# A change to a kernel

A Trainium2 kernel in raw Bass. Each change is traced through the code before it is run; then its result is given, and at the end why.

## The inputs

From the reference program:

~~~python
D_MODEL = 1024
BATCH = 1
SEQ = 256
DEPTH = 1
N_ATTN_HEADS = 8
ATTN_HEAD_DIM = 64
ATTN_WIDTH = N_ATTN_HEADS * ATTN_HEAD_DIM
MOBA_BLOCK = 256
MOBA_TOPK = 3
Q_BLOCK = 128
GMLP_GROUPS = 8
GMLP_GROUP_DIM = 64
GMLP_WIDTH = GMLP_GROUPS * GMLP_GROUP_DIM
GMLP_CHUNK = 128
IN_SPLITS = (ATTN_WIDTH, 2 * ATTN_WIDTH, 3 * ATTN_WIDTH,
             3 * ATTN_WIDTH + GMLP_WIDTH, 3 * ATTN_WIDTH + 2 * GMLP_WIDTH,
             3 * ATTN_WIDTH + 2 * GMLP_WIDTH + D_MODEL)
IN_COLS = 3 * ATTN_WIDTH + 2 * GMLP_WIDTH + 2 * D_MODEL
PEER_HEADS = 8
PEER_N_KEYS = 128
PEER_N_EXPERTS = PEER_N_KEYS * PEER_N_KEYS
PEER_QUERY_DIM = 256
PEER_HALF = PEER_QUERY_DIM // 2
PEER_TOPK = 16
PEER_TOKEN_BLOCK = 128
ALPHA = float((2.0 * DEPTH) ** 0.25)
BETA = float((8.0 * DEPTH) ** -0.25)
LN_EPS = 1e-5
kernel_name = 'moba_gmlp_peer_deepnorm_adaln_block'
_drawn_inputs = setup_inputs
def setup_inputs(seed: int = 0) -> dict:
    key = jax.random.key(seed)
    ks = jax.random.split(key, 24)
    L, D = DEPTH, D_MODEL
    nrm = lambda k, shape, s: jax.random.normal(k, shape, jnp.float32) * s
    return {
        'x': nrm(ks[0], (BATCH, SEQ, D), 1.0),
        'c': nrm(ks[1], (BATCH, D), 1.0),
        'w_cond': nrm(ks[2], (L, D, 6 * D), 0.2 * D ** -0.5),
        'b_cond': nrm(ks[3], (L, 6 * D), 0.01),
        'w_in': nrm(ks[4], (L, D, IN_COLS), D ** -0.5),
        'w_attn_up': nrm(ks[5], (L, ATTN_WIDTH, D), ATTN_WIDTH ** -0.5),
        'w_gmlp_up': nrm(ks[6], (L, GMLP_WIDTH, D), GMLP_WIDTH ** -0.5),
        'w_out': nrm(ks[7], (L, D, D), BETA * D ** -0.5),
        'sgu_ln_g': 1.0 + nrm(ks[8], (L, GMLP_GROUPS, GMLP_GROUP_DIM), 0.02),
        'sgu_ln_b': nrm(ks[9], (L, GMLP_GROUPS, GMLP_GROUP_DIM), 0.02),
        'w_spatial': nrm(ks[10], (L, GMLP_GROUPS, GMLP_CHUNK, GMLP_CHUNK), 0.5 * GMLP_CHUNK ** -0.5),
        'b_spatial': 1.0 + nrm(ks[11], (L, GMLP_GROUPS, GMLP_CHUNK), 0.02),
        'ln1_g': 1.0 + nrm(ks[12], (L, D), 0.02),
        'ln1_b': nrm(ks[13], (L, D), 0.02),
        'w_peer_q': nrm(ks[14], (L, D, PEER_HEADS * PEER_QUERY_DIM), D ** -0.5),
        'peer_sub_keys': nrm(ks[15], (L, PEER_HEADS, 2, PEER_N_KEYS, PEER_HALF), PEER_HALF ** -0.5),
        'peer_u': nrm(ks[16], (L, PEER_N_EXPERTS, D), D ** -0.5),
        'peer_v': nrm(ks[17], (L, PEER_N_EXPERTS, D), BETA),
        'ln2_g': 1.0 + nrm(ks[18], (L, D), 0.02),
        'ln2_b': nrm(ks[19], (L, D), 0.02),
    }
def setup_inputs(seed=0):
    import zlib
    import numpy as np
    out = dict(_drawn_inputs(seed))
    spreads = {}
    factors = {'sgu_ln_g': 15.884,
     'sgu_ln_b': 17.181,
     'b_spatial': 3.417,
     'ln2_g': 24.55,
     'ln2_b': 23.992}
    for name, (base, spread) in spreads.items():
        noise = np.random.default_rng([zlib.crc32(name.encode()), seed]).standard_normal(out[name].shape)
        drawn = base * np.exp(spread * noise) if base else spread * noise
        out[name] = __import__('jax').numpy.asarray(drawn.astype(out[name].dtype))
    for name, factor in factors.items():
        out[name] = (out[name] * factor).astype(out[name].dtype)
    return out
~~~

## The kernel

This version passes the check below. Parts that the changes do not touch are left out, as marked.

~~~python
from contextlib import ExitStack
import concourse.bass as bass
from concourse import mybir
F32 = mybir.dt.float32
I32 = mybir.dt.int32
U32 = mybir.dt.uint32
ALU = mybir.AluOpType
ACT = mybir.ActivationFunctionType
AX_X = mybir.AxisListType.X
P = 128
SEQ = 256
D = 1024
TILES = SEQ // P
KC = D // P
HEADS = 8
HD = 64
WIDTH = HEADS * HD
WC = WIDTH // P
BLK = 512
SLOTS = 4
PAIRS = TILES * HEADS
NKEYS = 128
TOPK = 16
GROUP = 8
SHIFT, MASK = 4, TOPK - 1
ALPHA = 2.0 ** 0.25
EPS = 1e-5
LOWEST = -3.0e38
FAR = -1.0e30
STREAM = [("c", 0), ("c", 1), ("c", 2), ("c", 3), ("in", 0), ("in", 1), ("c", 4), ("in", 2), ("c", 5), ("c", 6),
          ("in", 3), ("c", 7), ("in", 4), ("c", 8), ("in", 5), ("c", 9), ("in", 6), ("c", 10), ("in", 7), ("c", 11),
          ("in", 8), ("ua", 0), ("ug", 0), ("o", 0), ("o", 1)]
SLOT = {b: n % SLOTS for n, b in enumerate(STREAM)}
TURN = {b: n // SLOTS for n, b in enumerate(STREAM)}
IN_Q, IN_K, IN_V, IN_GU, IN_GV, IN_GA, IN_GG = 0, 1, 2, 3, 4, 5, 7
PIECES = 18
TE_ROWS = {0: 2, 1: 2, 2: 2, 3: 1}
DVE_ROWS = (1, 3, 5)
PE_ROWS = tuple(e for e in range(GROUP) if e not in DVE_ROWS)
GT1, SH2, SC2, GT2 = range(4)
LN_G, LN_B = 0, 1
UROW, VROW, ROWS = 4, 12, 16
def build(nc, x, c, w_cond, b_cond, w_in, w_attn_up, w_gmlp_up, w_out, sgu_ln_g, sgu_ln_b,
          w_spatial, b_spatial, ln1_g, ln1_b, w_peer_q, peer_sub_keys, peer_u, peer_v, ln2_g, ln2_b, out):
    with ExitStack() as ctx:
        def sb(name, shape, dt=F32):
            return ctx.enter_context(nc.sbuf_tensor(name, shape, dt))
        def sem(name):
            return ctx.enter_context(nc.semaphore(name))
        x_sb = sb("x_sb", [P, TILES, D])
        h_sb = sb("h_sb", [P, TILES, D])
        hT = sb("hT", [P, KC, SEQ])
        wpq = sb("wpq", [P, HEADS * KC * 256])
        small = sb("small", [P, 3 * 1024])
# ... lines 55 to 58 left out
        ring = sb("ring", [P, ROWS * D])
        ident = sb("ident", [P, P])
        ones = sb("ones", [P, P])
        zero_tile = sb("zero_tile", [P, P])
        c_col = sb("c_col", [P, 3, KC])
        mod1 = sb("mod1", [P, 2, KC])
# ... lines 65 to 82 left out
        EARLY = 6
# ... lines 84 to 87 left out
        cacc = ln2[:, 0, :].rearrange("p (a n) -> p a n", a=2)
# ... lines 89 to 118 left out
        idx = small[:, 2870:2902].bitcast(U32)
        def row(first, e):
            r = (first + e) % ROWS
            return ring[:, r * D:(r + 1) * D]
        u_ring = [row(UROW, e) for e in range(GROUP)]
        v_ring = [row(VROW, e) for e in range(GROUP)]
        def slot(b):
            return ring[:, SLOT[b] * KC * BLK:(SLOT[b] + 1) * KC * BLK]
        bank = [ctx.enter_context(nc.psum_tensor(f"bank{i}", [P, BLK], F32)) for i in range(8)]
        PIECE_BANKS = (0, 1)
        SCORE_BANKS = (2, 3)
        TURN_BANK, GATE_BANK, ATTN_BANK, COND_BANK = 4, 5, 6, 7
        UP_BANKS = ((0, 1, 4, 5), (4, 5, 2, 3))
        OUT_BANKS = ((2, 3), (4, 5))
        XT_BANKS, HT_BANKS = (2, 3, 4, 5), (6, 7)
        WT_BANKS = (2, 3, 4, 5, 6, 2)
        Q_BANK, QT_BANK = 0, 1
        ACC_BANKS = ((2, 3), (4, 5))
        x_in = sem("x_in")
        c_in = sem("c_in")
        bcond_in = [sem(f"bcond_in{i}") for i in range(2)]
        keys_in = sem("keys_in")
        spat_in = sem("spat_in")
        sgu_in = sem("sgu_in")
        b_spat_in = sem("b_spat_in")
        w_arrived = [sem(f"w_arrived{i}") for i in range(SLOTS)]
        c_first = {n: sem(f"c{n}_first") for n in (2, 3)}
        in0_first = sem("in0_first")
        ln1_in = sem("ln1_in")
        ln2_in = sem("ln2_in")
        wpq_in = [sem(f"wpq_in{i}") for i in range(2)]
        u_in = [sem(f"u_in{i}") for i in range(GROUP)]
        v_in = [sem(f"v_in{i}") for i in range(GROUP)]
        out_stored = sem("out_stored")
        consts = sem("consts")
        spat_masked = sem("spat_masked")
        dve_step = sem("dve_step")
# ... lines 156 to 160 left out
        cacc_ready = sem("cacc_ready")
        cond_sum = sem("cond_sum")
        cond_saved = sem("cond_saved")
        xT_ready = sem("xT_ready")
        mod1_ready = sem("mod1_ready")
        wT_ready = sem("wT_ready")
        wT_saved = sem("wT_saved")
        hT_saved_act = sem("hT_saved_act")
        hT_saved_dve = sem("hT_saved_dve")
        h2T_ready = sem("h2T_ready")
        h2T_saved = sem("h2T_saved")
        piece_ready = sem("piece_ready")
# ... lines 173 to 209 left out
        def hold(engine, turn, s, value):
            engine.wait_ge(s, value)
            engine.sem_inc(turn, 1)
        block = ctx.enter_context(nc.Block())
        @block.sync
        def _(sp):
            w_of = {
                "c": w_cond[0].rearrange("(p k) n -> p k n", k=KC),
                "in": w_in[0].rearrange("(k p) n -> p k n", p=P),
                "o": w_out[0].rearrange("(k p) n -> p k n", p=P),
            }
            up_of = {"ua": w_attn_up[0].rearrange("(k p) n -> p k n", p=P),
                     "ug": w_gmlp_up[0].rearrange("(k p) n -> p k n", p=P)}
            sp.dma_start(x_sb[:], x[0].rearrange("(t p) d -> p t d", p=P)).then_inc(x_in, 16)
            for n, b in enumerate(STREAM):
                kind, i = b
                if n >= SLOTS:
                    old, j = STREAM[n - SLOTS]
                    if old == "c":
                        sp.wait_ge(cacc_ready, j + 1)
                        if j in TE_ROWS:
                            sp.wait_ge(cond_sum, j + 1)
                    elif old == "in":
                        sp.wait_ge(piece_ready, 2 * j + 2)
                    else:
                        sp.wait_ge(up_ready, KC)
                if kind in up_of:
                    sp.dma_start(slot(b).rearrange("p (k n) -> p k n", k=WC), up_of[kind]).then_inc(w_arrived[SLOT[b]], 16)
                else:
                    dst, src = slot(b).rearrange("p (k n) -> p k n", k=KC), w_of[kind][:, :, i * BLK:(i + 1) * BLK]
                    if b in (("c", 2), ("c", 3)):
                        sp.dma_start(dst[:, 0:KC // 2, :], src[:, 0:KC // 2, :]).then_inc(c_first[i], 16)
                        dst, src = dst[:, KC // 2:KC, :], src[:, KC // 2:KC, :]
                    if b == ("in", 0):
                        sp.dma_start(dst[:, :, 0:SEQ], src[:, :, 0:SEQ]).then_inc(in0_first, 16)
                        dst, src = dst[:, :, SEQ:BLK], src[:, :, SEQ:BLK]
                    sp.dma_start(dst, src).then_inc(w_arrived[SLOT[b]], 16)
                if b == ("c", 4):
                    sp.dma_start(cond[:].rearrange("p a n -> p (a n)"),
                                 b_cond[0:1, 2 * D:6 * D].broadcast_to([P, 4 * D])).then_inc(bcond_in[1], 16)
                if b == ("c", 10):
                    sp.dma_start(ln1[:, LN_G, :], ln1_g[0:1, :].broadcast_to([P, D])).then_inc(ln1_in, 16)
                    sp.dma_start(ln1[:, LN_B, :], ln1_b[0:1, :].broadcast_to([P, D])).then_inc(ln1_in, 16)
            wq_of = w_peer_q[0].rearrange("(k p) n -> p k n", p=P)
            for h in range(HEADS):
                if h == 0:
                    sp.wait_ge(attn_ready, HEADS)
                    sp.wait_ge(gate_saved, 2)
                if h >= EARLY:
                    sp.wait_ge(merged, 4 * (h - EARLY + 1))
                sp.dma_start(wpq[:, h * KC * 256:(h + 1) * KC * 256].rearrange("p (k n) -> p k n", k=KC),
                             wq_of[:, :, h * 256:(h + 1) * 256]).then_inc(wpq_in[int(h >= EARLY)], 16)
            sp.wait_ge(cond_sum, 12)
            sp.dma_start(ln2[:, LN_G, :], ln2_g[0:1, :].broadcast_to([P, D])).then_inc(ln2_in, 16)
            sp.dma_start(ln2[:, LN_B, :], ln2_b[0:1, :].broadcast_to([P, D])).then_inc(ln2_in, 16)
            for t in range(TILES):
                for i in range(2):
                    sp.wait_ge(out_ready, 2 * t + i + 1)
                    cols = slice(i * BLK, (i + 1) * BLK)
                    sp.dma_start(out[0, t * P:(t + 1) * P, cols], h_sb[:, t, cols]).then_inc(out_stored, 16)
            sp.wait_ge(out_stored, 16 * 2 * TILES)
        @block.gpsimd
        def _(pool):
            nc.gpsimd.memset(ones[:], 1.0).then_inc(consts, 1)
            nc.gpsimd.memset(eps[:], EPS).then_inc(consts, 1)
            nc.gpsimd.memset(ident[:], 0.0).then_inc(consts, 1)
# ... lines 276 to 294 left out
                def gather(table, dst, e, k, landed):
                    nc.gpsimd.indirect_dma_start(
                        out=dst[e], out_offset=None, in_=table[0],
                        in_offset=bass.IndirectOffsetOnAxis(ap=idx[:, k:k + 1], axis=0)).then_inc(landed[e], 16)
# ... lines 299 to 313 left out
        def _(act):
            act.dma_start(c_col[:, 0, :], c[0].rearrange("(p k) -> p k", k=KC)).then_inc(c_in, 16)
            act.dma_start(b1, b_cond[0, 0:2 * D].rearrange("(k n) -> k n", n=P)).then_inc(bcond_in[0], 16)
            act.wait_ge(c_in, 16)
            nc.scalar.activation(c_col[:, 1, :], c_col[:, 0, :], ACT.Tanh, scale=0.5).then_inc(silu_tanh, 1)
            def root(n):
                act.wait_ge(var_ready, n + 1)
                nc.scalar.activation(std[:, n, 0:1], moments[:, n, 1:2], ACT.Sqrt, bias=eps[:]).then_inc(std_ready, 1)
            act.wait_ge(consts, 2)
            root(0)
            root(1)
            def save_wT(n):
                act.wait_ge(wT_ready, n + 1)
                dst = spatT[:, 4 * n:4 * n + 4, :] if n < 2 else keysT[:, 4 * n - 8:4 * n - 4, :]
                nc.scalar.activation(dst.rearrange("p g t -> p (g t)"), bank[WT_BANKS[n]][:], ACT.Copy).then_inc(wT_saved, 1)
            act.wait_ge(xT_ready, 1)
            act.wait_ge(mod1_ready, 2)
            for r in (0, 2):
                for m in range(2):
                    k = 2 * r + m
                    nc.scalar.activation(hT[:, k, :], bank[XT_BANKS[r]][:, m * SEQ:(m + 1) * SEQ], ACT.Identity,
                                         scale=mod1[:, 1, k:k + 1], bias=mod1[:, 0, k:k + 1]).then_inc(hT_saved_act, 1)
            act.dma_start(spat_nat, w_spatial[0].rearrange("g t s -> t g s")).then_inc(spat_in, 16)
            act.dma_start(keys_nat, peer_sub_keys[0].rearrange("h c n d -> n (h c) d")).then_inc(keys_in, 16)
            for i in range(2):
                act.dma_start(b_spat[i * HD:(i + 1) * HD, :, :], b_spatial[0].rearrange("(c a) t -> a c t", a=2)[i:i + 1]
                              .broadcast_to([HD, WC, P])).then_inc(b_spat_in, 16)
            for i, v in enumerate((sgu_ln_g, sgu_ln_b)):
                act.dma_start(sgu_gb[:, i, :], v[0:1].rearrange("a g d -> a (g d)").broadcast_to([P, WIDTH])).then_inc(sgu_in, 16)
            def save_h2T(t):
                act.wait_ge(h2T_ready, t + 1)
                for r in range(2):
                    nc.scalar.activation(hT[:, 4 * r:4 * r + 4, t * P:(t + 1) * P],
                                         bank[HT_BANKS[r]][:].rearrange("p (k n) -> p k n", n=P), ACT.Copy).then_inc(h2T_saved, 1)
            def piece(n):
                b, half = n // 2, n % 2
                act.wait_ge(piece_ready, n + 1)
                src = bank[PIECE_BANKS[n % 2]][:]
                two = slice(2 * half, 2 * half + 2)
                if b == IN_Q:
                    ins = nc.scalar.activation(qT[:, two, :].rearrange("p c t -> p (c t)"), src, ACT.Copy, scale=HD ** -0.5)
                elif b == IN_K:
                    ins = nc.scalar.activation(kT[:, two, :].rearrange("p c t -> p (c t)"), src, ACT.Copy)
                elif b == IN_V:
                    ins = nc.scalar.activation(v_sb[:, half, :], src, ACT.Copy)
                elif b == IN_GU:
                    ins = nc.scalar.activation(uT[:, two, :].rearrange("p c t -> p (c t)"), src, ACT.Gelu)
                elif b == IN_GV:
                    ins = nc.scalar.activation(gv[:, half, :], src, ACT.Gelu)
                else:
                    which = int(b >= IN_GG)
                    first = 4 * (b - (IN_GG if which else IN_GA)) + 2 * half
                    ins = nc.scalar.activation(gates_v[:, :, first:first + 2, which, :],
                                               src.rearrange("p (c t n) -> p t c n", c=2, t=TILES), ACT.Tanh, scale=0.5)
                ins.then_inc(piece_saved, 1)
            for n in range(2 * IN_GA):
# ... lines 370 to 373 left out
                if n == 5:
                    for m in range(2, 6):
                        save_wT(m)
            act.wait_ge(gvar_ready, 1)
            nc.scalar.activation(gst[:, 2, :], gst[:, 1, :], ACT.Sqrt, bias=eps[:], scale=1.0 / HD).then_inc(gstd_ready, 1)
            for j in range(HEADS + 2):
                if j < HEADS:
                    for t in range(TILES):
                        act.wait_ge(max_ready, 2 * j + t + 1)
                        cols = slice(0, P) if t == 0 else slice(P, 3 * P)
                        nc.scalar.activation(probs[:, j % 2, cols], probs[:, j % 2, cols], ACT.Exp, bias=amax[:, j, t:t + 1],
# ... lines 385 to 387 left out
                if 1 <= j <= HEADS:
                    act.wait_ge(turned, j)
                    if j >= 3:
                        act.wait_ge(attn_ready, j - 2)
                    nc.scalar.activation(probsT[:, (j - 1) % 2, :], bank[TURN_BANK][:, 0:3 * P], ACT.Copy).then_inc(turned_saved, 1)
                if j == HEADS:
                    piece(PIECES - 1)
                if j >= 3 and j % 2 == 1:
                    m = (j - 3) // 2
                    act.wait_ge(attn_ready, 2 * m + 2)
                    nc.scalar.activation(attnT[:, m, :], bank[ATTN_BANK][:, (m % 2) * SEQ:(m % 2 + 1) * SEQ],
                                         ACT.Copy).then_inc(attn_saved, 1)
            def save_scores(p):
                if not (isinstance(p, int) and p == 0):
                    act.wait_ge(q_ready, p)
                    nc.scalar.activation(q_tok, bank[Q_BANK][:, 0:256], ACT.Copy).then_inc(q_saved, 1)
                act.wait_ge(qT_ready, p + 1)
                nc.scalar.activation(qTs.rearrange("p c t -> p (c t)"), bank[QT_BANK][:, 0:256], ACT.Copy).then_inc(qT_saved, 1)
                act.wait_ge(s_ready, p + 1)
                nc.scalar.activation(sc, bank[QT_BANK][:, 256:512], ACT.Copy).then_inc(s_saved, 1)
            def softmax_exp(p, a):
                act.wait_ge(best_ready, p + 1)
                nc.scalar.activation(expv[:, a, :], best, ACT.Exp, bias=nbest[:, a:a + 1],
                                     accum_out=esum[:, a:a + 1]).then_inc(wexp_done, 1)
            def weigh(i, a, following=True):
                p = 2 * i + a
                if following:
                    save_scores(p + 1)
                for g in range(2):
                    n = 2 * p + g
                    act.wait_ge(dots_done, GROUP * n + 2 * GROUP)
                    nc.scalar.activation(gcol[:, g, :], acol[:, g, :], ACT.Gelu).then_inc(gelu_done, 1)
                    act.wait_ge(wts_ready, n + 1)
                    for e in PE_ROWS if (following, g) == (False, 1) else range(GROUP):
                        if e % 2 == 0:
                            act.wait_ge(v_used, GROUP * n + e + 2)
                        nc.scalar.activation(diag[:, e, :], ident[:], ACT.Copy, scale=wts[:, g, e:e + 1]).then_inc(diag_ready, 1)
                    if g == 0 and following:
# ... lines 426 to 444 left out
        def _(dve):
            steps = [0]
            def link(ins):
                steps[0] += 1
                ins.then_inc(dve_step, 1)
                dve.wait_ge(dve_step, steps[0])
            V = nc.vector
            def variance(n, src):
                for i in range(2):
                    last = V.bn_stats(stats[:, n, i, :], src[:, i * BLK:(i + 1) * BLK])
                    if i == 0:
                        last.then_inc(dve_step, 1)
                        steps[0] += 1
                link(last)
                V.bn_aggr(moments[:, n, :], stats[:, n, :, :].rearrange("p a b -> p (a b)")).then_inc(var_ready, 1)
            def normalise(n, dst, src):
                dve.wait_ge(std_ready, n + 1)
                link(V.reciprocal(std[:, n, 1:2], std[:, n, 0:1]))
                return V.tensor_scalar(dst, src, moments[:, n, 0:1], std[:, n, 1:2], ALU.subtract, ALU.mult)
# ... lines 464 to 467 left out
            link(V.scalar_tensor_tensor(out=c_col[:, 2, :], in0=c_col[:, 1, :], scalar=1.0, in1=c_col[:, 0, :],
                                        op0=ALU.add, op1=ALU.mult))
            link(V.tensor_scalar(c_col[:, 2, :], c_col[:, 2, :], 0.5, None, ALU.mult))
            for t in range(TILES):
                normalise(t, h_sb[:, t, :], x_sb[:, t, :]).then_inc(xn_done, 1)
            def cond_block(n):
                b = ("c", n)
                if n in c_first:
                    dve.wait_ge(c_first[n], 16)
                else:
                    dve.wait_ge(w_arrived[SLOT[b]], 16 * (TURN[b] + 1))
                if n >= 2:
                    dve.wait_ge(cond_sum, n - 1)
                w = slot(b).rearrange("p (k n) -> p k n", k=KC)
                acc = cacc[:, n % 2, :]
                link(V.tensor_scalar(acc, w[:, 0, :], c_col[:, 2, 0:1], None, ALU.mult))
                last_row = KC - 1 - TE_ROWS.get(n, 0)
                for k in range(1, last_row + 1):
                    if n in c_first and k == KC // 2:
                        dve.wait_ge(w_arrived[SLOT[b]], 16)
                    ins = V.scalar_tensor_tensor(out=acc, in0=w[:, k, :], scalar=c_col[:, 2, k:k + 1], in1=acc,
                                                 op0=ALU.mult, op1=ALU.add)
                    if k < last_row:
                        link(ins)
                ins.then_inc(cacc_ready, 1)
            def cond_save(n):
                dve.wait_ge(cond_sum, n + 1)
                if n == 4:
                    dve.wait_ge(bcond_in[1], 16)
                row = n // 2 - 2
                part = cond[:, row, (n % 2) * BLK:(n % 2 + 1) * BLK]
                one = 0.0 if row == SH2 else 1.0
                V.scalar_tensor_tensor(out=part, in0=bank[COND_BANK][:], scalar=one, in1=part,
                                       op0=ALU.add, op1=ALU.add).then_inc(cond_saved, 1)
            for n in range(4):
                cond_block(n)
            dve.wait_ge(cond_sum, 4)
            V.tensor_copy(mod1[:, 0, :], bank[COND_BANK][:, 0:KC]).then_inc(mod1_ready, 1)
            V.tensor_scalar(mod1[:, 1, :], bank[COND_BANK][:, KC:2 * KC], 1.0, None, ALU.add).then_inc(mod1_ready, 1)
            dve.wait_ge(mod1_ready, 2)
            dve.wait_ge(xT_ready, 1)
            for r in (1, 3):
                for m in range(2):
                    k = 2 * r + m
                    V.tensor_scalar(hT[:, k, :], bank[XT_BANKS[r]][:, m * SEQ:(m + 1) * SEQ], mod1[:, 1, k:k + 1],
                                    mod1[:, 0, k:k + 1], ALU.mult, ALU.add).then_inc(hT_saved_dve, 1)
            for n in range(4, 9):
                cond_block(n)
                if n > 4:
                    cond_save(n - 1)
            cond_save(8)
            def wide(v):
                return v.unsqueeze(2).broadcast_to([P, 2 * HEADS, HD])
            sq = scratch.rearrange("p (g n) -> p g n", n=HD)
            dve.wait_ge(piece_saved, 2 * IN_GV + 2)
            link(V.tensor_reduce(gst[:, 0, :], gv_g, AX_X, ALU.add))
            link(V.tensor_scalar(gst[:, 0, :], gst[:, 0, :], 1.0 / HD, None, ALU.mult))
            link(V.tensor_tensor(gv_g, gv_g, wide(gst[:, 0, :]), ALU.subtract))
            link(V.tensor_tensor(sq, gv_g, gv_g, ALU.mult))
            V.tensor_reduce(gst[:, 1, :], sq, AX_X, ALU.add).then_inc(gvar_ready, 1)
            dve.wait_ge(gstd_ready, 1)
            link(V.reciprocal(gst[:, 3, :], gst[:, 2, :]))
# ... lines 530 to 536 left out
            def save_gate(r):
                dve.wait_ge(gate_ready, r + 1)
                if r == 0:
                    dve.wait_ge(b_spat_in, 32)
                else:
                    dve.wait_ge(gate_saved, r)
                part = uT[:, 2 * r:2 * r + 2, :].rearrange("p c t -> p (c t)")
                gate = scratch[:, 0:BLK]
                link(V.tensor_tensor(gate.rearrange("p (c t n) -> p c t n", c=2, t=TILES),
                                     bank[GATE_BANK][:].rearrange("p (c t n) -> p c t n", c=2, t=TILES),
                                     b_spat[:, 2 * r:2 * r + 2, :].unsqueeze(2).broadcast_to([P, 2, TILES, P]), ALU.add))
                V.tensor_tensor(part, part, gate, ALU.mult).then_inc(gate_saved, 1)
            dve.wait_ge(consts, 12)
            for j in range(HEADS):
# ... lines 551 to 556 left out
                for t in range(TILES):
                    cols = slice(0, P) if t == 0 else slice(P, 3 * P)
                    V.tensor_reduce(amax[:, j, t:t + 1], pj[:, cols], AX_X, ALU.max, negate=True).then_inc(max_ready, 1)
                dve.wait_ge(exp_done, 2 * j + 2)
                link(V.reciprocal(asum[:, 1, j, :], asum[:, 0, j, :]))
                for t in range(TILES):
                    cols = slice(0, P) if t == 0 else slice(P, 3 * P)
                    V.tensor_scalar(pj[:, cols], pj[:, cols], asum[:, 1, j, t:t + 1], None, ALU.mult).then_inc(probs_ready, 1)
                if j in (0, 2, 4):
                    cond_block(9 + j // 2)
# ... lines 567 to 571 left out
            def merge(t):
                tmp = scratch[:, 0:BLK]
                for r in range(KC // 2):
# ... lines 575 to 582 left out
                    V.tensor_tensor(hT[:, 2 * r:2 * r + 2, t * P:(t + 1) * P], halves[:, :, 0, :], halves[:, :, 1, :],
                                    ALU.add).then_inc(merged, 1)
            dve.wait_ge(piece_saved, PIECES)
            merge(0)
            def residual(n, t, banks, gate, halve, dst, ready, counts, base=None):
                for i in range(2):
                    cols = slice(i * BLK, (i + 1) * BLK)
# ... lines 590 to 598 left out
                V.bn_aggr(moments[:, n, :], stats[:, n, :, :].rearrange("p a b -> p (a b)")).then_inc(var_ready, 1)
            def centre(n, dst, src, g):
                dve.wait_ge(var_ready, n + 1)
                link(V.scalar_tensor_tensor(out=dst, in0=src, scalar=moments[:, n, 0:1], in1=g,
                                            op0=ALU.subtract, op1=ALU.mult))
                dve.wait_ge(std_ready, n + 1)
                link(V.reciprocal(std[:, n, 1:2], std[:, n, 0:1]))
            def scale_shift(n, dst, src, b, i):
                cols = slice(i * BLK, (i + 1) * BLK)
                return V.scalar_tensor_tensor(out=dst[:, cols], in0=src[:, cols], scalar=std[:, n, 1:2], in1=b[:, cols],
                                              op0=ALU.mult, op1=ALU.add)
            TOPK_STEPS = 23
            class Steps:
                def __init__(self, p, n):
                    self.p, self.n = p, n
                def __call__(self, *many):
                    for ins in many:
                        self.n += 1
                        ins.then_inc(topk_step, 1)
                    hold(dve, dve_turn, topk_step, self.p * TOPK_STEPS + self.n)
            HALF_STEPS = 11
# ... lines 620 to 634 left out
            def topk_sums(p, a):
# ... lines 636 to 657 left out
                V.scalar_tensor_tensor(out=idx[:, a * TOPK:(a + 1) * TOPK], in0=sel[:, 0:TOPK], scalar=float(NKEYS),
                                       in1=sel[:, TOPK:2 * TOPK], op0=ALU.mult, op1=ALU.add).then_inc(idx_ready, 1)
            def weights(p, a, g):
                if g == 0:
                    dve.wait_ge(wexp_done, p + 1)
                    V.reciprocal(rsum[:, a:a + 1], esum[:, a:a + 1]).then_inc(rsum_ready, 1)
                dve.wait_ge(rsum_ready, p + 1)
                dve.wait_ge(gelu_done, 2 * p + g + 1)
                V.scalar_tensor_tensor(out=wts[:, g, :], in0=gcol[:, g, :], scalar=rsum[:, a:a + 1],
                                       in1=expv[:, a, g * GROUP:(g + 1) * GROUP], op0=ALU.mult, op1=ALU.mult).then_inc(wts_ready, 1)
            def dots(i, a, t, following=True):
                p = 2 * i + a
                for g in range(2):
                    for e in range(GROUP):
                        dve.wait_ge(u_in[e], 16 * (2 * p + g + 1))
                        V.tensor_tensor_reduce(u_ring[e], u_ring[e], h_sb[:, t, :], 1.0, 0.0, ALU.mult, ALU.add,
                                               acol[:, g, e:e + 1]).then_inc(dots_done, 1)
                    if g == 0 and following:
                        topk_halves(p + 1)
                    weights(p, a, g)
                    if g == 0 and following:
                        topk_sums(p + 1, 1 - a)
            def norm_and_modulate(t):
                n = 2 + 2 * t
                ht, xt = h_sb[:, t, :], x_sb[:, t, :]
                residual(n, t, OUT_BANKS[t], GT1, 0.5, ht, o_ready, (2 * t + 1, 2 * t + 2))
                centre(n, ht, ht, ln1[:, LN_G, :])
                for i in range(2):
                    link(scale_shift(n, xt, ht, ln1[:, LN_B, :], i))
                    link(V.bn_stats(stats[:, n + 1, i, :], xt[:, i * BLK:(i + 1) * BLK]))
                V.bn_aggr(moments[:, n + 1, :], stats[:, n + 1, :, :].rearrange("p a b -> p (a b)")).then_inc(var_ready, 1)
                centre(n + 1, ht, xt, cond[:, SC2, :])
                for i in range(2):
                    scale_shift(n + 1, ht, ht, cond[:, SH2, :], i).then_inc(h2_ready, 1)
            def own_rows():
# ... lines 693 to 705 left out
                return base
            def finish(t, base=None):
                n, ht = 6 + t, h_sb[:, t, :]
                if t == 0:
                    all_rows = GROUP + HEADS * TOPK
                    residual(n, t, ACC_BANKS[t], GT2, 1.0, ht, v_used, (all_rows, all_rows))
                else:
                    residual(n, t, ACC_BANKS[t], GT2, 1.0, ht, acc_ready, (1, 2), base)
                centre(n, ht, ht, ln2[:, LN_G, :])
                for i in range(2):
                    scale_shift(n, ht, ht, ln2[:, LN_B, :], i).then_inc(out_ready, 1)
# ... lines 717 to 740 left out
        def _(pe):
            T = nc.tensor
            pe.wait_ge(consts, 8)
            for t in range(TILES):
                pe.wait_ge(xn_done, t + 1)
                for k in range(KC):
                    last = T.transpose(bank[XT_BANKS[k // 2]][:, k % 2 * SEQ + t * P:k % 2 * SEQ + (t + 1) * P],
                                       h_sb[:, t, k * P:(k + 1) * P], ident[:])
            last.then_inc(xT_ready, 1)
            pe.wait_ge(bcond_in[0], 16)
            T.matmul(bank[COND_BANK][:, 0:2 * KC], b1, ident[0:2 * KC, 0:2 * KC], start=True, stop=False, skip_group_check=True)
            def cond_columns(n):
                b = ("c", n)
                w = slot(b).rearrange("p (k n) -> p k n", k=KC)
                pe.wait_ge(w_arrived[SLOT[b]], 16)
                for m in range(BLK // P):
                    k = n * (BLK // P) + m
                    for row in range(KC - TE_ROWS[n], KC):
                        T.matmul(bank[COND_BANK][:, k:k + 1], w[:, row, m * P:(m + 1) * P], c_col[:, 2, row:row + 1],
                                 start=False, stop=False, skip_group_check=True)
                pe.wait_ge(cacc_ready, n + 1)
                for m in range(BLK // P):
                    k = n * (BLK // P) + m
                    last = T.matmul(bank[COND_BANK][:, k:k + 1], cacc[:, n % 2, m * P:(m + 1) * P], ones[:, 0:1],
                                    start=False, stop=True, skip_group_check=True)
                last.then_inc(cond_sum, 1)
            for n in range(4):
                cond_columns(n)
            def cond_total(n):
                pe.wait_ge(cacc_ready, n + 1)
                if n > 4:
                    pe.wait_ge(cond_saved, n - 4)
                T.matmul(bank[COND_BANK][:], ones[:], cacc[:, n % 2, :], start=True, stop=True).then_inc(cond_sum, 1)
            def turn_weights(n):
                if n == 5:
                    pe.wait_ge(wT_saved, 1)
                for g in range(4):
                    src = spat_nat[:, 4 * n + g, :] if n < 2 else keys_nat[:, 4 * n - 8 + g, :]
                    last = T.transpose(bank[WT_BANKS[n]][:, g * P:(g + 1) * P], src, ident[:])
                last.then_inc(wT_ready, 1)
            def arrived(b):
                pe.wait_ge(w_arrived[SLOT[b]], 16 * (TURN[b] + 1))
            def piece(n, parts=(0, 1)):
                b, half = n // 2, n % 2
                w = slot(("in", b)).rearrange("p (k n) -> p k n", k=KC)
                if n == 0:
                    pe.wait_ge(in0_first, 16)
                elif half == 0 or n == 1:
                    arrived(("in", b))
                if n >= 2 and 0 in parts:
                    pe.wait_ge(piece_saved, n - 1)
                dst = bank[PIECE_BANKS[n % 2]]
                if b in (IN_V, IN_GV):
                    for k in range(KC):
                        last = T.matmul(dst[:], hT[:, k, half * P:(half + 1) * P], w[:, k, :], start=(k == 0), stop=(k == KC - 1))
                else:
                    for m in parts:
                        col = (2 * half + m) * P
                        for i, k in enumerate(HT_ORDER):
                            if (n, m) == (0, 0):
                                pe.wait_ge(hT_saved_dve if k // 2 % 2 else hT_saved_act, i // 2 + 1)
                            last = T.matmul(dst[:, m * SEQ:(m + 1) * SEQ], w[:, k, col:col + P], hT[:, k, :],
                                            start=(i == 0), stop=(i == KC - 1))
                if 1 in parts:
                    last.then_inc(piece_ready, 1)
            HT_ORDER = (0, 2, 1, 3, 4, 6, 5, 7)
            for b in range(IN_GA):
                piece(2 * b)
                piece(2 * b + 1)
                if b == 1:
                    pe.wait_ge(spat_masked, 1)
                    turn_weights(0)
                    turn_weights(1)
                if b == 2:
                    pe.wait_ge(keys_in, 16)
                    for n in range(2, 6):
                        turn_weights(n)
                if b:
                    cond_total(3 + b)
            cond_total(3 + IN_GA)
            def scores(j):
                rows = slice(HD * (j % 2), HD * (j % 2) + HD)
                if j == 0:
                    pe.wait_ge(wT_saved, 6)
                if j >= 2:
                    pe.wait_ge(max_ready, 2 * j - 2)
                dst = bank[SCORE_BANKS[j % 2]]
                T.matmul(dst[:, 0:P], qT[rows, j // 2, 0:P], kT[rows, j // 2, 0:P], start=True, stop=True)
                T.matmul(dst[:, P:3 * P], qT[rows, j // 2, P:SEQ], kT[rows, j // 2, :], start=True, stop=True).then_inc(scores_ready, 1)
            def turn(j):
                pe.wait_ge(probs_ready, 2 * j + 2)
                if j:
                    pe.wait_ge(turned_saved, j)
                for m in range(3):
                    last = T.transpose(bank[TURN_BANK][:, m * P:(m + 1) * P], probs[:, j % 2, m * P:(m + 1) * P], ident[:])
                last.then_inc(turned, 1)
            def attend(j):
                pe.wait_ge(turned_saved, j + 1)
                if j % 2 == 0 and j >= 2:
                    pe.wait_ge(attn_saved, j // 2)
                rows = slice(HD * (j % 2), HD * (j % 2) + HD)
                col = (j // 2 % 2) * SEQ
                dst = bank[ATTN_BANK]
                vh = [v_sb[:, t, j * HD:(j + 1) * HD] for t in range(TILES)]
                pt = probsT[:, j % 2, :]
                T.matmul(dst[rows, col:col + P], vh[0], pt[:, 0:P], start=True, stop=True)
                T.matmul(dst[rows, col + P:col + SEQ], vh[0], pt[:, P:2 * P], start=True, stop=False)
                T.matmul(dst[rows, col + P:col + SEQ], vh[1], pt[:, 2 * P:3 * P], start=False, stop=True).then_inc(attn_ready, 1)
            def spatial(r):
                if r == 0:
                    pe.wait_ge(vv_ready, 1)
                else:
                    pe.wait_ge(gate_saved, r)
                for g in range(4 * r, 4 * r + 4):
                    rows = slice(HD * (g % 2), HD * (g % 2) + HD)
                    for t in range(TILES):
                        col = (g // 2 % 2) * SEQ + t * P
                        dst = bank[GATE_BANK][rows, col:col + P]
                        last = T.matmul(dst, gv[:, t, g * HD:(g + 1) * HD], spatT[:, g, :], start=True, stop=True)
                last.then_inc(gate_ready, 1)
# ... lines 861 to 895 left out
            def project(t):
                for m in range(2):
                    arrived(("o", m))
                    w = slot(("o", m)).rearrange("p (k n) -> p k n", k=KC)
                    for k in range(KC):
                        if m == 0 and k % 2 == 0:
                            pe.wait_ge(merged, KC // 2 * t + k // 2 + 1)
                        last = T.matmul(bank[OUT_BANKS[t][m]][:], hT[:, k, t * P:(t + 1) * P], w[:, k, :],
                                        start=(k == 0), stop=(k == KC - 1))
                    last.then_inc(o_ready, 1)
            def transpose_h(t):
                for k in range(KC):
                    if k % (KC // 2) == 0:
                        pe.wait_ge(h2_ready, 2 * t + k // (KC // 2) + 1)
                    last = T.transpose(bank[HT_BANKS[k // 4]][:, k % 4 * P:(k % 4 + 1) * P], h_sb[:, t, k * P:(k + 1) * P], ident[:])
                last.then_inc(h2T_ready, 1)
            def retrieve(p, t, filler=None):
                h = p - HEADS * t
                if isinstance(p, int) and p == 0:
# ... lines 915 to 935 left out
            def clear(t):
                for m in range(2):
                    last = T.matmul(bank[ACC_BANKS[t][m]][:, 0:BLK], zeros, h_sb[:, t, m * BLK:(m + 1) * BLK], start=True,
                                    stop=False, skip_group_check=True)
                return last
            def add_rows(i, a, t, following=None):
                p = 2 * i + a
                if following is not None:
# ... lines 944 to 990 left out
_INS = ['x', 'c', 'w_cond', 'b_cond', 'w_in', 'w_attn_up', 'w_gmlp_up', 'w_out', 'sgu_ln_g', 'sgu_ln_b',
        'w_spatial', 'b_spatial', 'ln1_g', 'ln1_b', 'w_peer_q', 'peer_sub_keys', 'peer_u', 'peer_v', 'ln2_g', 'ln2_b']
def kernel(**inputs):
# ... lines 994 to 999 left out
    for name in _INS:
        a = _np.ascontiguousarray(inputs[name])
        arrays[f"in_{name}_dram"] = a
        args.append(nc.dram_tensor(f"in_{name}_dram", a.shape, _mybir.dt.from_np(a.dtype), kind="ExternalInput").ap())
    out = nc.dram_tensor("out_0_dram", (1, SEQ, D), F32, kind="ExternalOutput").ap()
# ... lines 1005 to 1008 left out
~~~

## The check

Each version is built for the chip and then run in the instruction-level simulator with its race detector on. The run must end, and the outputs must be finite and agree with the reference within bounds. A version can fail by a data race, a semaphore race, a deadlock, NaN or inf, wrong values, a read of memory that it has not written, or a refusal by the build. The simulator fills memory that was never written with NaN and refuses most reads of bytes that still belong to an earlier tile.

## Change 1, to the kernel above

~~~diff
--- before.py
+++ after.py
@@ -27,19 +27,22 @@
 EPS = 1e-5
 LOWEST = -3.0e38
 FAR = -1.0e30
-STREAM = [("c", 0), ("c", 1), ("c", 2), ("c", 3), ("in", 0), ("in", 1), ("c", 4), ("in", 2), ("c", 5), ("c", 6),
+STREAM = [("c", 0), ("c", 2), ("in", 0), ("in", 1), ("c", 1), ("c", 3), ("in", 2), ("c", 4), ("c", 5), ("c", 6),
           ("in", 3), ("c", 7), ("in", 4), ("c", 8), ("in", 5), ("c", 9), ("in", 6), ("c", 10), ("in", 7), ("c", 11),
           ("in", 8), ("ua", 0), ("ug", 0), ("o", 0), ("o", 1)]
-SLOT = {b: n % SLOTS for n, b in enumerate(STREAM)}
-TURN = {b: n // SLOTS for n, b in enumerate(STREAM)}
+HEAD = 6
+SLOT = {b: (n if n < HEAD else n - HEAD) % SLOTS for n, b in enumerate(STREAM)}
+TURN = {b: sum(SLOT[e] == SLOT[b] for e in STREAM[:n]) for n, b in enumerate(STREAM)}
+BEFORE = {b: next((e for e in reversed(STREAM[:n]) if SLOT[e] == SLOT[b]), None) for n, b in enumerate(STREAM)}
+C_PLACE = {n: p for p, n in enumerate([0, 2, 1, 3, 4, 5, 6, 7, 8, 9, 10, 11])}
 IN_Q, IN_K, IN_V, IN_GU, IN_GV, IN_GA, IN_GG = 0, 1, 2, 3, 4, 5, 7
 PIECES = 18
-TE_ROWS = {0: 2, 1: 2, 2: 2, 3: 1}
+TE_ROWS = {0: 2, 1: 0, 2: 2, 3: 0}
 DVE_ROWS = (1, 3, 5)
 PE_ROWS = tuple(e for e in range(GROUP) if e not in DVE_ROWS)
 GT1, SH2, SC2, GT2 = range(4)
 LN_G, LN_B = 0, 1
-UROW, VROW, ROWS = 4, 12, 16
+UROW, VROW, ROWS = 12, 4, 16
 def build(nc, x, c, w_cond, b_cond, w_in, w_attn_up, w_gmlp_up, w_out, sgu_ln_g, sgu_ln_b,
           w_spatial, b_spatial, ln1_g, ln1_b, w_peer_q, peer_sub_keys, peer_u, peer_v, ln2_g, ln2_b, out):
     with ExitStack() as ctx:
@@ -125,13 +128,13 @@
         def slot(b):
             return ring[:, SLOT[b] * KC * BLK:(SLOT[b] + 1) * KC * BLK]
         bank = [ctx.enter_context(nc.psum_tensor(f"bank{i}", [P, BLK], F32)) for i in range(8)]
-        PIECE_BANKS = (0, 1)
+        PIECE_BANKS = (0, 1, 2, 3) + 7 * (0, 1)
         SCORE_BANKS = (2, 3)
         TURN_BANK, GATE_BANK, ATTN_BANK, COND_BANK = 4, 5, 6, 7
         UP_BANKS = ((0, 1, 4, 5), (4, 5, 2, 3))
         OUT_BANKS = ((2, 3), (4, 5))
         XT_BANKS, HT_BANKS = (2, 3, 4, 5), (6, 7)
-        WT_BANKS = (2, 3, 4, 5, 6, 2)
+        WT_BANKS = (4, 5, 6, 2, 3, 4)
         Q_BANK, QT_BANK = 0, 1
         ACC_BANKS = ((2, 3), (4, 5))
         x_in = sem("x_in")
@@ -142,8 +145,8 @@
         sgu_in = sem("sgu_in")
         b_spat_in = sem("b_spat_in")
         w_arrived = [sem(f"w_arrived{i}") for i in range(SLOTS)]
-        c_first = {n: sem(f"c{n}_first") for n in (2, 3)}
-        in0_first = sem("in0_first")
+        c_first = {n: sem(f"c{n}_first") for n in (2, 1, 3)}
+        in_first = [sem(f"in{n}_first") for n in range(2)]
         ln1_in = sem("ln1_in")
         ln2_in = sem("ln2_in")
         wpq_in = [sem(f"wpq_in{i}") for i in range(2)]
@@ -221,14 +224,14 @@
             up_of = {"ua": w_attn_up[0].rearrange("(k p) n -> p k n", p=P),
                      "ug": w_gmlp_up[0].rearrange("(k p) n -> p k n", p=P)}
             sp.dma_start(x_sb[:], x[0].rearrange("(t p) d -> p t d", p=P)).then_inc(x_in, 16)
-            for n, b in enumerate(STREAM):
+            for b in STREAM:
                 kind, i = b
-                if n >= SLOTS:
-                    old, j = STREAM[n - SLOTS]
+                if BEFORE[b] is not None:
+                    old, j = BEFORE[b]
                     if old == "c":
-                        sp.wait_ge(cacc_ready, j + 1)
-                        if j in TE_ROWS:
-                            sp.wait_ge(cond_sum, j + 1)
+                        sp.wait_ge(cacc_ready, C_PLACE[j] + 1)
+                        if TE_ROWS.get(j):
+                            sp.wait_ge(cond_sum, C_PLACE[j] + 1)
                     elif old == "in":
                         sp.wait_ge(piece_ready, 2 * j + 2)
                     else:
@@ -237,13 +240,16 @@
                     sp.dma_start(slot(b).rearrange("p (k n) -> p k n", k=WC), up_of[kind]).then_inc(w_arrived[SLOT[b]], 16)
                 else:
                     dst, src = slot(b).rearrange("p (k n) -> p k n", k=KC), w_of[kind][:, :, i * BLK:(i + 1) * BLK]
-                    if b in (("c", 2), ("c", 3)):
-                        sp.dma_start(dst[:, 0:KC // 2, :], src[:, 0:KC // 2, :]).then_inc(c_first[i], 16)
+                    early = c_first.get(i) if kind == "c" else in_first[i] if kind == "in" and i < 2 else None
+                    if early is not None:
+                        sp.dma_start(dst[:, 0:KC // 2, :], src[:, 0:KC // 2, :]).then_inc(early, 16)
                         dst, src = dst[:, KC // 2:KC, :], src[:, KC // 2:KC, :]
-                    if b == ("in", 0):
-                        sp.dma_start(dst[:, :, 0:SEQ], src[:, :, 0:SEQ]).then_inc(in0_first, 16)
-                        dst, src = dst[:, :, SEQ:BLK], src[:, :, SEQ:BLK]
-                    sp.dma_start(dst, src).then_inc(w_arrived[SLOT[b]], 16)
+                    if early is None or kind == "c":
+                        sp.dma_start(dst, src).then_inc(w_arrived[SLOT[b]], 16)
+                    if b == ("c", 3):
+                        for n in range(2):
+                            later = slot(("in", n)).rearrange("p (k n) -> p k n", k=KC)[:, KC // 2:KC, :]
+                            sp.dma_start(later, w_of["in"][:, KC // 2:KC, n * BLK:(n + 1) * BLK]).then_inc(w_arrived[SLOT[("in", n)]], 16)
                 if b == ("c", 4):
                     sp.dma_start(cond[:].rearrange("p a n -> p (a n)"),
                                  b_cond[0:1, 2 * D:6 * D].broadcast_to([P, 4 * D])).then_inc(bcond_in[1], 16)
@@ -327,8 +333,8 @@
                 dst = spatT[:, 4 * n:4 * n + 4, :] if n < 2 else keysT[:, 4 * n - 8:4 * n - 4, :]
                 nc.scalar.activation(dst.rearrange("p g t -> p (g t)"), bank[WT_BANKS[n]][:], ACT.Copy).then_inc(wT_saved, 1)
             act.wait_ge(xT_ready, 1)
-            act.wait_ge(mod1_ready, 2)
             for r in (0, 2):
+                act.wait_ge(mod1_ready, 2 + r)
                 for m in range(2):
                     k = 2 * r + m
                     nc.scalar.activation(hT[:, k, :], bank[XT_BANKS[r]][:, m * SEQ:(m + 1) * SEQ], ACT.Identity,
@@ -348,7 +354,7 @@
             def piece(n):
                 b, half = n // 2, n % 2
                 act.wait_ge(piece_ready, n + 1)
-                src = bank[PIECE_BANKS[n % 2]][:]
+                src = bank[PIECE_BANKS[n]][:]
                 two = slice(2 * half, 2 * half + 2)
                 if b == IN_Q:
                     ins = nc.scalar.activation(qT[:, two, :].rearrange("p c t -> p (c t)"), src, ACT.Copy, scale=HD ** -0.5)
@@ -476,15 +482,16 @@
                     dve.wait_ge(c_first[n], 16)
                 else:
                     dve.wait_ge(w_arrived[SLOT[b]], 16 * (TURN[b] + 1))
-                if n >= 2:
-                    dve.wait_ge(cond_sum, n - 1)
+                place = C_PLACE[n]
+                if place >= 2:
+                    dve.wait_ge(cond_sum, place - 1)
                 w = slot(b).rearrange("p (k n) -> p k n", k=KC)
-                acc = cacc[:, n % 2, :]
+                acc = cacc[:, place % 2, :]
                 link(V.tensor_scalar(acc, w[:, 0, :], c_col[:, 2, 0:1], None, ALU.mult))
                 last_row = KC - 1 - TE_ROWS.get(n, 0)
                 for k in range(1, last_row + 1):
                     if n in c_first and k == KC // 2:
-                        dve.wait_ge(w_arrived[SLOT[b]], 16)
+                        dve.wait_ge(w_arrived[SLOT[b]], 16 * (TURN[b] + 1))
                     ins = V.scalar_tensor_tensor(out=acc, in0=w[:, k, :], scalar=c_col[:, 2, k:k + 1], in1=acc,
                                                  op0=ALU.mult, op1=ALU.add)
                     if k < last_row:
@@ -499,14 +506,15 @@
                 one = 0.0 if row == SH2 else 1.0
                 V.scalar_tensor_tensor(out=part, in0=bank[COND_BANK][:], scalar=one, in1=part,
                                        op0=ALU.add, op1=ALU.add).then_inc(cond_saved, 1)
-            for n in range(4):
-                cond_block(n)
-            dve.wait_ge(cond_sum, 4)
-            V.tensor_copy(mod1[:, 0, :], bank[COND_BANK][:, 0:KC]).then_inc(mod1_ready, 1)
-            V.tensor_scalar(mod1[:, 1, :], bank[COND_BANK][:, KC:2 * KC], 1.0, None, ALU.add).then_inc(mod1_ready, 1)
-            dve.wait_ge(mod1_ready, 2)
-            dve.wait_ge(xT_ready, 1)
             for r in (1, 3):
+                cond_block(r // 2)
+                cond_block(2 + r // 2)
+                dve.wait_ge(cond_sum, r + 1)
+                ks = slice(2 * r - 2, 2 * r + 2)
+                V.tensor_copy(mod1[:, 0, ks], bank[COND_BANK][:, ks]).then_inc(mod1_ready, 1)
+                V.tensor_scalar(mod1[:, 1, ks], bank[COND_BANK][:, KC + 2 * r - 2:KC + 2 * r + 2], 1.0, None, ALU.add).then_inc(mod1_ready, 1)
+                dve.wait_ge(mod1_ready, r + 1)
+                dve.wait_ge(xT_ready, 1)
                 for m in range(2):
                     k = 2 * r + m
                     V.tensor_scalar(hT[:, k, :], bank[XT_BANKS[r]][:, m * SEQ:(m + 1) * SEQ], mod1[:, 1, k:k + 1],
@@ -752,20 +760,20 @@
             def cond_columns(n):
                 b = ("c", n)
                 w = slot(b).rearrange("p (k n) -> p k n", k=KC)
-                pe.wait_ge(w_arrived[SLOT[b]], 16)
+                place = C_PLACE[n]
+                if TE_ROWS[n]:
+                    arrived(b)
                 for m in range(BLK // P):
                     k = n * (BLK // P) + m
                     for row in range(KC - TE_ROWS[n], KC):
                         T.matmul(bank[COND_BANK][:, k:k + 1], w[:, row, m * P:(m + 1) * P], c_col[:, 2, row:row + 1],
                                  start=False, stop=False, skip_group_check=True)
-                pe.wait_ge(cacc_ready, n + 1)
+                pe.wait_ge(cacc_ready, place + 1)
                 for m in range(BLK // P):
                     k = n * (BLK // P) + m
-                    last = T.matmul(bank[COND_BANK][:, k:k + 1], cacc[:, n % 2, m * P:(m + 1) * P], ones[:, 0:1],
+                    last = T.matmul(bank[COND_BANK][:, k:k + 1], cacc[:, place % 2, m * P:(m + 1) * P], ones[:, 0:1],
                                     start=False, stop=True, skip_group_check=True)
                 last.then_inc(cond_sum, 1)
-            for n in range(4):
-                cond_columns(n)
             def cond_total(n):
                 pe.wait_ge(cacc_ready, n + 1)
                 if n > 4:
@@ -783,30 +791,55 @@
             def piece(n, parts=(0, 1)):
                 b, half = n // 2, n % 2
                 w = slot(("in", b)).rearrange("p (k n) -> p k n", k=KC)
-                if n == 0:
-                    pe.wait_ge(in0_first, 16)
-                elif half == 0 or n == 1:
+                if half == 0:
                     arrived(("in", b))
-                if n >= 2 and 0 in parts:
+                if n >= 4 and 0 in parts:
                     pe.wait_ge(piece_saved, n - 1)
-                dst = bank[PIECE_BANKS[n % 2]]
+                dst = bank[PIECE_BANKS[n]]
                 if b in (IN_V, IN_GV):
                     for k in range(KC):
                         last = T.matmul(dst[:], hT[:, k, half * P:(half + 1) * P], w[:, k, :], start=(k == 0), stop=(k == KC - 1))
                 else:
                     for m in parts:
                         col = (2 * half + m) * P
-                        for i, k in enumerate(HT_ORDER):
-                            if (n, m) == (0, 0):
-                                pe.wait_ge(hT_saved_dve if k // 2 % 2 else hT_saved_act, i // 2 + 1)
+                        for i, k in enumerate(range(KC)):
                             last = T.matmul(dst[:, m * SEQ:(m + 1) * SEQ], w[:, k, col:col + P], hT[:, k, :],
                                             start=(i == 0), stop=(i == KC - 1))
                 if 1 in parts:
                     last.then_inc(piece_ready, 1)
-            HT_ORDER = (0, 2, 1, 3, 4, 6, 5, 7)
+            HALVES = ((0, 2, 1, 3), (4, 6, 5, 7))
+            def half_piece(n, part):
+                b, half = n // 2, n % 2
+                w = slot(("in", b)).rearrange("p (k n) -> p k n", k=KC)
+                if part == 0:
+                    pe.wait_ge(in_first[b], 16)
+                else:
+                    arrived(("in", b))
+                dst = bank[PIECE_BANKS[n]]
+                for m in range(2):
+                    col = (2 * half + m) * P
+                    for i, k in enumerate(HALVES[part]):
+                        if (n, m) == (0, 0):
+                            pe.wait_ge(hT_saved_dve if k // 2 % 2 else hT_saved_act, 2 * part + i // 2 + 1)
+                        last = T.matmul(dst[:, m * SEQ:(m + 1) * SEQ], w[:, k, col:col + P], hT[:, k, :],
+                                        start=(part, m, i) == (0, 0, 0), stop=(part, i) == (1, 3), skip_group_check=True)
+                if part == 1:
+                    last.then_inc(piece_ready, 1)
+            cond_columns(0)
+            cond_columns(2)
+            half_piece(0, 0)
+            half_piece(1, 0)
+            cond_columns(1)
+            half_piece(2, 0)
+            cond_columns(3)
+            half_piece(3, 0)
             for b in range(IN_GA):
-                piece(2 * b)
-                piece(2 * b + 1)
+                if b < 2:
+                    half_piece(2 * b, 1)
+                    half_piece(2 * b + 1, 1)
+                else:
+                    piece(2 * b)
+                    piece(2 * b + 1)
                 if b == 1:
                     pe.wait_ge(spat_masked, 1)
                     turn_weights(0)
~~~

### Trace

1. Hunks in order.
- Constants: `STREAM` reordered; `HEAD`, `BEFORE`, `C_PLACE` new; `SLOT` and `TURN` recomputed; `TE_ROWS` is 0 for c1 and c3; `UROW`/`VROW` exchanged.
- Banks: `PIECE_BANKS` has 18 entries, with 2 and 3 for pieces 2 and 3; `WT_BANKS` is (4,5,6,2,3,4).
- Semaphores: `c_first` gains c1; `in_first[0..1]` replaces `in0_first`.
- SP: reuse waits go through `BEFORE`; in0 and in1 are split by k, and their later halves are issued after c3.
- ACT: `mod1_ready` wait per r; `bank[PIECE_BANKS[n]]`.
- DVE: `place` in `cond_block`; conditioning, mod1 and hT done in two rounds.
- PE: `cond_columns` uses `place` and `arrived`; its loop is removed; `piece` waits change; `half_piece` and a new prologue are added.

2. Slots. Stream positions 0 to 5 give c0:0, c2:1, in0:2, in1:3, c1:0, c3:1. From position 6 the count restarts: in2:0, c4:1, c5:2, c6:3, in3:0, c7:1, in4:2, c8:3 and so on, ending in8:2, ua:3, ug:0, o0:1, o1:2. `BEFORE` gives c1←c0, c3←c2, in2←c1, c4←c3, c5←in0, c6←in1; from in3 on, the predecessor is four places back, as before. The `up_ready` branch is never reached.

3. Ring rows. A slot is 4096 columns, four rows. `UROW` 12 gives rows 12–15 and 0–3, slots 3 and 0, last held by ua and ug. `VROW` 4 gives slots 1 and 2, last held by o0 and o1. The old layout put u rows over ua/ug (slots 1, 2) and v rows over o0/o1 (slots 3, 0). The exchange preserves that pairing. The gather waits in gather_pair are left out.

4. Arrival counts. c0 raises `w_arrived[0]` to 16; c1's second half raises it to 32, and `cond_block(1)` waits 16*(1+1) at k=4; in2 makes 48, TURN 2. Slot 1: c2's second half 16, c3's 32, c4's 48. Slot 2: in0 sends its first half to `in_first[0]` only, since `if early is None or kind == "c"` skips the rest; the later loop adds 16, and `arrived` wants 16. Slot 3 likewise for in1. Can another DMA fill these counts? c1 is issued after `cacc_ready` 1 and `cond_sum` 1, both after the c0 arrival was waited on; c3 after 2 and 2; c5 after `piece_ready` 2, c6 after 4. No two increments of one such semaphore overlap here.

5. Reuse of c1 and c3. `TE_ROWS.get(1)` is 0, so in2 waits only `cacc_ready` 3. Does PE still read c1's slot? `range(KC - 0, KC)` is empty, so only DVE reads it, and place 2 finishes at `cacc_ready` 3. c3 is place 3 and c4 waits 4. That is enough.

6. cacc parity. Places: c0 0, c2 1, c1 2, c3 3. DVE writes and PE reads `place % 2`. `cond_block(1)` waits `cond_sum` 1, `cond_block(3)` waits 2. PE raises `cond_sum` in order 0, 2, 1, 3, which matches the places. From c4 on place equals n, so `cond_total`'s `n % 2` agrees.

7. COND_BANK, bank 7. Round r=1: after `cond_sum` 2 DVE reads columns 0:4 (c0) and 8:12 (c2). Round r=3 reads 4:8 and 12:16 after `cond_sum` 4. Can PE write bank 7 during the first read? The next writer, `cond_columns(1)`, has no row matmuls and starts with `pe.wait_ge(cacc_ready, place + 1)`, value 3. DVE raises that only after `dve.wait_ge(mod1_ready, r + 1)`, value 2, so both reads are complete. `cond_total(4)` waits `cacc_ready` 5, after `mod1_ready` 4. The bank collision, which the Trainium skill's PSUM page calls a hardware error, is kept out. b1's single start precedes every column accumulation.

8. hT and mod1. ACT r=0 waits 2 and uses k=0,1, inside slice 0:4; r=2 waits 4 and uses k=4,5, inside 4:8. DVE r=1 does k=2,3, r=3 does k=6,7. Part 0 waits: k=0 act 1, k=2 dve 1, k=1 act 2, k=3 dve 2. Part 1: k=4 act 3, k=6 dve 3, k=5 act 4, k=7 dve 4. They are issued at (n,m)=(0,0), the first use of each part.

9. Does writing bank 2 or 3 destroy transposed x? They hold k=0,1 and k=2,3. `half_piece(0, 0)` waited hT_saved_act 2 and hT_saved_dve 2, so those reads are over before pieces 2 and 3 start. Banks 4 and 5 are untouched until `turn_weights(0)`, after counts of 4 were waited on.

10. Split accumulation. Only (part,m,i)=(0,0,0) has start. The PSUM page states that a start clears the bits of the whole 2 KiB bank on the written quadrants; M is 128, so all four. The m=1 columns then overwrite on first touch, and part 1 adds. No other start touches banks 0–3 between parts: the interleaved `cond_columns` use bank 7. `skip_group_check=True` is given throughout. Each `piece_ready` follows the last part-1 matmul.

11. Piece banks. Pieces 4, 5, 6 use 0, 1, 0. Piece 4 waits `piece_saved` 3, covering piece 0; piece 5 waits 4; piece 6 waits 5, covering piece 4. Piece 17 uses bank 1 and waits 16, covering piece 15. `turn_weights(3)` and `(4)` take banks 2 and 3 after piece 5's wait of 4, so pieces 2 and 3 are saved. `turn_weights(5)` reuses bank 4 and waits `wT_saved` 1, the save of n=0. Scores in banks 2 and 3 wait `wT_saved` 6. Part of ACT's save calls is left out.

12. Deadlock? SP: c1 needs c0 consumed, c3 needs c2; neither needs an in block. PE: c0, c2, half pieces 0 and 1 (in_first[0], mod1 round 1), c1, half piece 2, c3, half piece 3. DVE round 2 needs c1 and c3, and `cond_sum` 4 needs no later half. The later halves follow c3 on SP without a wait. c5 needs `piece_ready` 2 and c6 needs 4, both raised before PE waits for spat_masked or `cond_total(4)`. `cond_total(5)` needs c5 and the save of c4; in3 and c7 follow piece 5. A middle trip, c8 on cacc 7, needs block 6, thus c6 and `cond_sum` 5: available. No cycle appears.

13. Names and legality. `arrived` and `HALVES` are defined before the calls. The removed `cond_columns` loop is replaced by four calls, each once. c_col is ordered by the earlier `xn_done` waits. Two more semaphores are added. `HT_ORDER` vanishes with its only printed use.

14. Weighing. No fault was found. The riskiest access is PE's bank 7 write in `cond_columns(1)` beside DVE's mod1 read, closed by `pe.wait_ge(cacc_ready, place + 1)` together with zero `TE_ROWS`. What remains is unseen lines that might alias ring rows or use removed names. The forecast is a pass.

Verdict before the run: it passes the check (chance of passing: 88 in 100).

### Result

The version passed the check. It also gave the right result on a Trainium2 chip.

## Why change 1 passed

A near version failed with a data race:

~~~text
RaceCondition: Single-core race (core 0)
READ(ring) without proper synchronization with prior op WRITE(ring) that updates w_arrived0 to 32, but this READ only waited on w_arrived0 >= 16. The prior op is SDMA packets on HWDGE queue of SP (qSPDynamicHW) engines 0,1,2,3,4,5,6,7,8,9,10,11,12,13,14,15 (#7 on engine 0).
Prior Instruction I-61 :  SP DMACopy out=[dt.float32@ring_set+2048:[[16384, 128], [512, 4], [1, 512]]] in=[dt.float32@in_w_cond_dram_set+25088:[[49152, 128], [6144, 4], [1, 512]]] queue=qSPDynamicHW mode=Copy oob_is_err=True cce_op=AluOpType.bypass single_packet=False ant_dge_precooked=True  update:S[w_arrived0]+=16
[cut]
~~~

From that version to this one:

~~~diff
--- before.py
+++ after.py
@@ -492,5 +492,5 @@
                 for k in range(1, last_row + 1):
                     if n in c_first and k == KC // 2:
-                        dve.wait_ge(w_arrived[SLOT[b]], 16)
+                        dve.wait_ge(w_arrived[SLOT[b]], 16 * (TURN[b] + 1))
                     ins = V.scalar_tensor_tensor(out=acc, in0=w[:, k, :], scalar=c_col[:, 2, k:k + 1], in1=acc,
                                                  op0=ALU.mult, op1=ALU.add)
~~~

The place most easily broken is the second half of c1. In the new order c1 sits in slot 0 behind c0 and c3 in slot 1 behind c2, so `TURN` is 1 for both. Their first halves have their own semaphores in `c_first`. Their second halves raise `w_arrived` of the slot from 16 to 32. `dve.wait_ge(w_arrived[SLOT[b]], 16 * (TURN[b] + 1))` therefore asks for 32 before row 4.

The near version asked for 16, which c0's load had already supplied. The read is likely DVE's in `cond_block(1)`, though the part of the message shown does not name its instruction; the message names the prior operation I-61, a write at `ring_set+2048` (row 4 of slot 0) from offset 25088 = 4 × 6144 + 512, the c1 columns. It states that the write brings `w_arrived0` to 32 and the read waited for 16. The same fault for c3 in slot 1 is likely; the message shown does not reach it.

In the original kernel c2 and c3 were the first loads of slots 2 and 3, so 16 was the right count there.

The deciding rule comes from the code and message: a slot's semaphore is cumulative, so a wait must count earlier turns. The Trainium skill's DMA page adds that only a DMA's full increment means its data landed.

The trace in hindsight. Step 4 decided it: c1's second half raises slot 0's semaphore to 32, and `cond_block(1)` "waits 16*(1+1) at k=4". This is the very line the near version lacked, although step 14 ranked the bank 7 write as riskier; that closure, by the wait for `cacc_ready` 3, also holds on recount. Step 3 leaned on the left-out gather waits, step 11 on partly left-out save calls, and step 14 left unseen aliases and names open. The simulator's pass settles these for its checks; the chip gave the right result in its run. A chip run of the near version: not run.

To carry over. When a reordered stream of loads makes a split block a later user of its slot, recount every wait on that slot's cumulative semaphore, the wait in the middle of the block included, against the loads that came before.
